# A change to a kernel

A Trainium2 kernel in raw Bass. Each change is traced through the code before it is run; then its result is given, and at the end why.

## The inputs

From the reference program:

~~~python
D_MODEL = 1024
BATCH = 1
SEQ = 1024
DEPTH = 1
ATT_HEADS = 16
ATT_HEAD_DIM = 64
KV_LATENT = 128
IDX_HEADS = 8
IDX_DIM = 64
TOPK_MAX = 256
Q_BLOCK = 128
REL_BUCKETS = 32
REL_MAX_DIST = 128
SSM_INNER = 2 * D_MODEL
SSM_HEAD_DIM = 64
SSM_HEADS = SSM_INNER // SSM_HEAD_DIM
SSM_GROUPS = 4
SSM_HEADS_PER_GROUP = SSM_HEADS // SSM_GROUPS
SSM_STATE = 128
SSM_CONV = 4
SSM_CHUNK = 128
SSM_XBC = SSM_INNER + 2 * SSM_GROUPS * SSM_STATE
FFN_DIM = 2816
FFN_CONV = 3
EPS = 1e-6
IN_SPLITS = (
    ATT_HEADS * ATT_HEAD_DIM,
    KV_LATENT,
    IDX_HEADS * IDX_DIM,
    IDX_DIM,
    IDX_HEADS,
    SSM_INNER,
    SSM_XBC,
    SSM_HEADS,
    D_MODEL,
    D_MODEL,
)
IN_COLS = sum(IN_SPLITS)
MEM_TOKENS = 256
ROPE_THETA = 10000.0
RMS_EPS = 1e-6
NEG_INF = -1e30
MLA_HEADS = 8
Q_LORA = 256
KV_LORA = 128
MLA_NOPE = 64
MLA_ROPE = 32
MLA_QK = MLA_NOPE + MLA_ROPE
MLA_V = 64
MLA_W = MLA_HEADS * MLA_V
DIFF_HEADS = 4
DIFF_D = 32
DIFF_V = 2 * DIFF_D
MEM_HEADS = 4
def setup_inputs(seed=0):
    out = dict(first_inputs(seed))
    for name, value in second_inputs(seed + 1).items():
        if name != "x":
            out[name + "_2"] = value
    return out
def setup_inputs(seed=0):
    import zlib
    import numpy as np
    out = dict(_drawn_inputs(seed))
    spreads = {}
    factors = {'kv_norm': 5.002,
     'conv_ssm_b': 6.474,
     'conv_ffn_b': 7.479,
     'norm_g_2': 8.0,
     'mla_q_norm_g_2': 8.0,
     'mla_kv_norm_g_2': 8.0,
     'mla_qn_g_2': 8.0,
     'mla_kn_g_2': 8.0,
     'diff_qn_g_2': 8.0,
     'diff_kn_g_2': 8.0,
     'diff_lambda_2': 3.97,
     'diff_subln_g_2': 8.0,
     'mem_norm_g_2': 8.0,
     'mem_qn_g_2': 8.0,
     'mem_kn_g_2': 8.0}
    for name, (base, spread) in spreads.items():
        noise = np.random.default_rng([zlib.crc32(name.encode()), seed]).standard_normal(out[name].shape)
        drawn = base * np.exp(spread * noise) if base else spread * noise
        out[name] = __import__('jax').numpy.asarray(drawn.astype(out[name].dtype))
    for name, factor in factors.items():
        out[name] = (out[name] * factor).astype(out[name].dtype)
    return out
~~~

## The kernel

This version passes the check below. Parts that the changes do not touch are left out, as marked.

~~~python
import itertools
import math
from contextlib import ExitStack
import numpy as np
import concourse.bass as bass
from concourse import mybir
F32 = mybir.dt.float32
BF16 = mybir.dt.bfloat16
I32 = mybir.dt.int32
F32R = mybir.dt.float32r
ALU = mybir.AluOpType
ACT = mybir.ActivationFunctionType
AX = mybir.AxisListType
P = 128
S = 1024
D = 1024
TT = S // P
KT = D // P
EPS = 1e-6
HEADS, HD = 16, 64
LAT = 128
IDXH = 8
TOPK = 256
INNER = 2048
SSMH = 32
GROUPS = 4
HPG = SSMH // GROUPS
CONV = 4
FFN = 2816
FT = FFN // P
XT = (INNER + 2 * GROUPS * 128) // P
O_Q, O_C, O_QI, O_KI, O_WI, O_Z, O_X, O_DT, O_GA, O_GS = (
    0, 1024, 1152, 1664, 1728, 1736, 3784, 6856, 6888, 7912)
BUCKETS, REL_MAX = 32, 128
MEMT = 256
MLAH, NOPE, ROPE, MQK = 8, 64, 32, 96
DH, DD = 8, 32
MEMH = 4
LAM0 = 0.8 - 0.6 * math.exp(-0.3 * 0)
THETA = 10000.0
BIG = 1e30
LOW, TAKEN, SPLIT = -3e38, -3.4e38, -3.2e38
Kf = 1024
W_SLOTS = 8
EXTRA_SLOTS = (12, 13, 14, 15)
def bucket_table():
    n = np.maximum(255 - np.arange(384), 0)
    exact = BUCKETS // 2
    large = exact + (np.log(np.maximum(n, 1).astype(np.float32) / exact)
                     / math.log(REL_MAX / exact) * (BUCKETS - exact)).astype(np.int32)
    b = np.where(n < exact, n, np.minimum(large, BUCKETS - 1))
    out = (b[None, :] == np.arange(BUCKETS)[:, None]).astype(np.float32)
    out[BUCKETS - 1] -= 1.0
    return out
def hybrid_two_blocks(nc, t):
    ctx = ExitStack()
    with ctx:
        def sb(name, shape, dt=F32):
            return ctx.enter_context(nc.sbuf_tensor(name, shape, dt))
        def sem(name):
            return ctx.enter_context(nc.semaphore(name))
        arena_at = -(-nc.sbuf_base // 32) * 32
        arena = sb("arena", [P, 49 * Kf])
        rounded_tiles = {}
        def rounded(off):
            if off not in rounded_tiles:
                rounded_tiles[off] = nc.alloc_sbuf_tensor_at(f"rounded{off}", [P, Kf], F32R,
                                                             offset=arena_at + int(off * Kf) * 4)
            return rounded_tiles[off][:, :]
        def at(off, *shape):
            o, n = int(off * Kf), int(np.prod(shape))
            v = arena[:, o:o + n]
            if len(shape) == 2:
                v = v.rearrange("p (a b) -> p a b", b=shape[1])
            if len(shape) == 3:
                v = v.rearrange("p (a b c) -> p a b c", b=shape[1], c=shape[2])
            return v
# ... lines 78 to 80 left out
        after = scan[:, 1, :]
# ... lines 82 to 97 left out
        negmax4, rsum4, rinv4 = [[stat[:, 98 + 12 * m + 4 * n:102 + 12 * m + 4 * n] for n in range(3)] for m in range(3)]
# ... lines 99 to 104 left out
        ROWS = [("dt_bias", r_dtb), ("a_log", r_alog), ("d_skip", r_dskip),
# ... lines 106 to 108 left out
        COLS = [("conv_ssm_w", 0, 0, CONV * XT), ("conv_ssm_b", 0, 96, XT), ("norm_mix", 0, 120, KT),
# ... lines 110 to 112 left out
        COL_ROWS = [128, 88, 88, 44]
        N_CONSTS = len(COLS) + 4
        def dram(name, shape):
            return nc.dram_tensor(name, shape, F32, kind="Internal").ap()
# ... lines 117 to 123 left out
        psum = ctx.enter_context(nc.psum_tensor("psum", [P, 8, 512], F32))
# ... lines 125 to 129 left out
        tile_of, before = {}, {}
        def bank(name, n=1, place=None):
            b = place if place is not None else turn[0] if turn[0] + n <= 8 else 0
            turn[0] = (b + n) % 8
            before[name] = owner[b:b + n]
            used[b] += 1
            owner[b:b + n] = [(b, used[b])] * n
            tile_of[name] = (b, used[b], n)
            return psum_of(name)
        def psum_of(name):
            b, _, n = tile_of[name]
            return psum[:, b, :] if n == 1 else psum[:, b:b + n, :].rearrange("p a b -> p (a b)")
        def full(name):
            return filled[tile_of[name][0]]
        def completed(name):
            return filled[tile_of[name][0]], tile_of[name][1]
        def empty(name):
            return evacuated[tile_of[name][0]]
        def written(name):
            return evacuated[tile_of[name][0]], tile_of[name][1] + 1
        def vacated(name, k=0):
            b, count = before[name][k]
            return evacuated[b], count + 1
        wslot_in = [sem(f"wslot_in{i}") for i in range(W_SLOTS + len(EXTRA_SLOTS))]
        weights_split = sem("weights_split")
        weights, slot_count = {}, [0] * len(wslot_in)
        slot_user, next_slot = [None] * len(wslot_in), [0]
        order = []
        split_order = []
        spent_by = {}
        def slot_at(i):
            return 41 + i if i < W_SLOTS else EXTRA_SLOTS[i - W_SLOTS]
        def weight(name, pieces, gate=0, split=False, extra=None):
# ... lines 163 to 169 left out
            base = at(slot_at(i), Kf)
            slot_count[i] += 16 * len(pieces)
            weights[name] = (i, slot_count[i])
            order.append((name, i, earlier, [(base[:, 0:f * g].rearrange("p (a b) -> p a b", b=g)[:, :, lo:hi], src)
# ... lines 174 to 176 left out
        def loaded(name):
            i, count = weights[name]
            return wslot_in[i], count
        def weight_at(name, n):
            base = at(slot_at(weights[name][0]), Kf)
            return base[:, 0:(Kf // n) * n].rearrange("p (a b) -> p a b", b=n)
        def split(name):
            return weights_split, split_order.index(name) + 1
        def parts_at(name, n):
            i = weights[name][0]
            return [rounded(slot_at(s))[:, 0:(Kf // n) * n].rearrange("p (a b) -> p a b", b=n) for s in (i + 1, i)]
        def kp(ap):
            return ap.rearrange("(k p) n -> p k n", p=P)
        w_in = kp(t["w_in"][0])
        w_in2 = kp(t["w_in_2"][0])
        def w_cols(name, w, k0, kn, lo, n, gate=0, split=False):
            weight(name, [(kn, n, 0, n, w[:, k0:k0 + kn, lo:lo + n])], gate, split)
        def w_wide(name, w, kn, lo, n, gate=0, split=False):
            for k in range(0, kn, 2):
                w_cols((name, k), w, k, 2, lo, n, gate, split)
# ... lines 197 to 199 left out
        C_N = LAT + IDXH + SSMH
# ... lines 201 to 275 left out
        gate_in = sem("gate_in")
        merged_ready = sem("merged_ready")
        rows_spent = sem("rows_spent")
        resid = sem("resid")
        x1_out = sem("x1_out")
        silu_made = sem("silu_made")
        high_made = sem("high_made")
        parts_made = sem("parts_made")
        mem_in = sem("mem_in")
        nf_in = sem("nf_in")
        x3_out = sem("x3_out")
        pos_in = sem("pos_in")
        dn_spent = sem("dn_spent")
        angle = sem("angle")
        trig = sem("trig")
        w_small_in = sem("w_small_in")
        heads_ready = sem("heads_ready")
        sq_ready = sem("sq_ready")
        sq_made = sem("sq_made")
        maximum2 = sem("maximum2")
        exp2_ready = sem("exp2_ready")
        sums2_ready = sem("sums2_ready")
        second_scaled = sem("second_scaled")
        probs2_ready = sem("probs2_ready")
        probs4_ready = sem("probs4_ready")
        stack_high = sem("stack_high")
        stack_ready = sem("stack_ready")
        uk_doubled = sem("uk_doubled")
        out_done = sem("out_done")
        hT = at(0, KT, S)
        x_tok = at(8, TT, D)
        hs = at(16, 2, D)
        qT = at(8, KT, S)
        attT = qT
        zbuf = at(37.5, 4, 512)
        qiT, kiT = at(18, 4, S), at(22, S)
        ckvT = at(24, LAT * TT)
        score_off = {}
        o = 0
        for i in range(2, TT):
            score_off[i] = o
            o += (i + 1) * P
        scores = at(25, o)
        negmask = arena[:, int(29.25 * Kf):int(29.25 * Kf) + o // 2].bitcast(BF16)
        biasT = at(31.3125, HEADS, 256)
        ukT, uvT = at(35.3125, D), at(36.3125, D)
        row_stage = at(37.5, 4, P)
        onehot, relb = at(38, 384), at(38.5, HEADS)
        bias_row = at(38.75, 384 // 2 * 2)
# ... lines 325 to 332 left out
        PT_STEP = 384
# ... lines 334 to 337 left out
        def pT1_columns(u, b):
            d = b - 4 * (u["i"] // 4)
            start = (2048 + d * PT_STEP if u["i"] >= 4 else d * PT_STEP) if d >= 0 else b * 512
            return pT1[u["i"] // 4] + start / Kf
# ... lines 342 to 344 left out
        def xbc_at(j):
            return xsT[:, j, :] if j < 16 else bT[:, j - 16, :] if j < 20 else cT[:, j - 20, :]
# ... lines 347 to 368 left out
        act_parts = [[[rounded(off + n) for n in range(2)] for off in offs]
                     for offs in ((12, 14), (8, 38))]
        memx, memT, memkv, kmT = (at(8, 2, D), at(10, KT, MEMT), at(40, 2, 512),
                                   scan[:, :, :].rearrange("p (a c) b -> p a (c b)", a=2))
        nfb = at(12, D)
# ... lines 374 to 394 left out
        def chain(name, col, width, by_act=False):
            stat_n[name] = len(stat_n) + 1
            stat_at[name] = (col, width)
        for i in range(TT):
# ... lines 399 to 429 left out
        def high(name):
            return high_made, part_order.index(name) + 1
        def parts(name):
            return parts_made, part_order.index(name) + 1
        def down_step(c, k):
            return c * (FT - 1) + k + 1
        def stat_of(name, k=None):
            col, width = stat_at[name]
            return stat[:, col:col + width] if k is None else stat[:, col + k:col + k + 1]
        def rooted(name):
            return rstd_ready, stat_n[name]
        def bc(ap, n, axis=2):
            shape = list(ap.shape)
            return ap.unsqueeze(axis).broadcast_to(shape[:axis] + [n] + shape[axis:])
        block = ctx.enter_context(nc.Block())
        def chunks(n):
            return [(lo, min(n, lo + 512)) for lo in range(0, n, 512)]
        def unit(ph, i, nk, q, k, v, **more):
            return dict(ph=ph, i=i, nk=nk, q=q, k=k, v=v, **more)
        units1 = []
        for h in range(HEADS):
            for i in range(TT):
                r, j = 64 * (h % 2), h // 2
                units1.append(unit(
# ... lines 454 to 456 left out
                    mask=strip[:, (7 - i) * P:S] if i < 2 else negmask[:, score_off[i]:score_off[i] + (i + 1) * P]))
        N1 = len(units1)
        units2 = []
        for j in range(MLAH // 2):
            for i in range(TT):
                units2.append(dict(
                    ph="m", j=j, i=i, nk=i + 1, lanes=(0, 1), sums=True,
                    q=[qTm[0:MQK, 2 * j + m, i * P:(i + 1) * P] for m in range(2)],
                    k=lambda m, lo, hi, j=j: kTm[0:MQK, 2 * j + m, lo:hi],
                    v=lambda m, b, j=j: vM[:, b, (2 * j + m) * 64:(2 * j + m) * 64 + 64]))
        N_MLA = len(units2)
        for j in range(DH // 4):
            for i in range(TT):
                for h in (2 * j, 2 * j + 1):
                    units2.append(dict(
                        ph="d", j=j, i=i, nk=i + 1, h=h, lanes=(h % 2,), sums=h % 2 == 1,
                        q=[pB[64 * (h % 2) + 32 * m:64 * (h % 2) + 32 * m + 32, i, j * P:(j + 1) * P] for m in range(2)],
                        k=lambda m, lo, hi, h=h, j=j: pB[64 * (h % 2) + 32 * m:64 * (h % 2) + 32 * m + 32, lo // P:hi // P,
                                                         256 + j * P:256 + (j + 1) * P],
                        v=lambda m, b, j=j: pB[:, b, 512 + (2 * j + m) * 64:512 + (2 * j + m) * 64 + 64]))
        N_DIFF = len(units2)
        for j in range(MEMH // 2):
            for i in range(1, TT, 2):
                units2.append(dict(
                    ph="e", j=j, i=i, nk=2, lanes=(0, 1), sums=True,
                    q=[[pB[64 * m:64 * m + 64, i - 1 + n, 768 + j * P:768 + (j + 1) * P] for n in range(2)] for m in range(2)],
                    k=[kmT[64 * m:64 * m + 64, j, :] for m in range(2)],
                    v=lambda m, b, j=j: memkv[:, b, 256 + (2 * j + m) * 64:256 + (2 * j + m) * 64 + 64]))
        N2 = len(units2)
        def sweep_of(u):
            return "PV", u["ph"], u["h"], u["i"] // 4
        sweeps1 = [n for n, u in enumerate(units1) if u["i"] % 4 == 3]
        T_LAG1, PV_LAG1 = 4, 6
# ... lines 490 to 494 left out
        def lag2(n):
            return 2 if n < N_MLA else 3
        turned_at = {n + lag2(n): n for n in range(N2)}
        summed_at = {n + lag2(n) + 1: n for n, u in enumerate(units2) if u["i"] % 2 and u["sums"]}
        pair_end = {j: max(s for s, n in summed_at.items() if units2[n]["ph"] == "d" and units2[n]["j"] == j) + 1
                    for j in range(2)}
        STEPS2 = max(N2 + lag2(N2 - 1) + 3, pair_end[1] + 8)
        def summed(n):
            u = units2[n]
            return "PV", u["ph"], u["j"], u["i"] // 2
        def same_area(n):
            u = units2[n]
            done = [m for m in summed_at.values() if m < n and summed(m) != summed(n)
                    and units2[m]["i"] // 2 % 2 == u["i"] // 2 % 2]
            return summed(max(done)) if done else None
        def probs_of(n):
            return probs2[n % 2 if n < N_MLA else 2 + n % 4]
        def held_by(n):
            m = n - 2 if n < N_MLA else n - 4
            return m if m >= 0 and (n < N_MLA) == (m < N_MLA) else None
        def pT2_at(u, m, b):
            return pT2[u["i"] // 2 % 2][m] + b * 256 / Kf
        def scores2_bank(n):
            return (0, 4) if units2[n]["nk"] > 4 else (2 * (n % 2), 2)
        def scores2_of(n):
            return psum_of(("S2", n)).rearrange("p (m k) -> p m k", m=2)
        turned_probs = list(itertools.accumulate(len(u["lanes"]) for u in units2[:N_DIFF]))
        def last_group(u):
            return (u["nk"] - 1) // 4
        def end_phase(eng):
            eng.drain()
            eng.sem_inc(phase_done, 1)
        @block.tensor
        def _(pe):
            def mm(out, lhsT, rhs, start=True, stop=True):
                return pe.matmul(out, lhsT, rhs, start=start, stop=stop)
            def tr(out, src):
                n = src.shape[0]
                return pe.transpose(out, src, ident[0:n, 0:n])
            def four(name, blocks, place=None):
                out = bank(name, 1, place)
                pe.wait_ge(*vacated(name))
                for n, src in enumerate(blocks):
                    last = tr(out[:, n * P:(n + 1) * P], src)
                last.then_inc(full(name), 1)
            def stationary_weights(name, wnames, xT, both=False):
                for wn in wnames:
                    pe.wait_ge(*loaded(wn))
                if both:
                    out2 = bank(name, 2)
                    pe.wait_ge(*vacated(name))
                    pe.wait_ge(*vacated(name, 1))
                for half in range(2):
# ... lines 548 to 553 left out
                    for wn in wnames:
                        w = weight_at(wn, P)
                        for k in range(8):
                            last = mm(out, w[:, k, :], xT[:, n, half * 512:half * 512 + 512],
                                      n == 0, n == 8 * len(wnames) - 1)
                            n += 1
                    if not both:
# ... lines 561 to 565 left out
            def three(out, whigh, wlow, xhigh, xlow, first, last):
                mm(out, whigh, xlow, first, False)
                mm(out, whigh, xhigh, False, False)
                return mm(out, wlow, xhigh, False, last)
            def stationary_parts(name, wnames, xhigh, xlow, key=None, n0=0):
# ... lines 571 to 576 left out
                for wn in wnames:
                    wh, wl = parts_at(wn, P)
                    for k in range(8):
                        if key is not None:
                            pe.wait_ge(*parts((key, n0 + n)))
                        for lo in (0, 512):
                            last = three(out2[:, lo:lo + 512], wh[:, k, :], wl[:, k, :], xhigh[n0 + n][:, lo:lo + 512],
                                         xlow[n0 + n][:, lo:lo + 512], n == 0, n == 8 * len(wnames) - 1)
                        n += 1
                last.then_inc(full(name), 1)
# ... lines 587 to 621 left out
            def norm_tiles(key, src, n0, tiles, before=None):
                for tt in tiles:
                    pe.wait_ge(scaled, n0 + tt + 1)
                    for half in range(2):
                        four((key, tt, half), [src[:, tt % 2, (4 * half + n) * P:(4 * half + n + 1) * P] for n in range(4)])
# ... lines 627 to 675 left out
            def keys_twice(h):
                out = bank(("kk", h), 2)
                pe.wait_ge(*vacated(("kk", h)))
                pe.wait_ge(*vacated(("kk", h), 1))
                pe.wait_ge(uk_doubled, h + 1)
                for lo, hi in chunks(S):
                    last = mm(out[:, lo:hi], uk_twice[h % 2], ckvT[:, lo:hi])
                last.then_inc(full(("kk", h)), 1)
# ... lines 684 to 689 left out
            for s in range(STEPS1):
# ... lines 691 to 704 left out
                if s in turned_at1:
                    n = turned_at1[s]
                    u = units1[n]
                    probs = probs1[n % len(probs1)]
                    pe.wait_ge(probs_ready, n + 1)
                    for grp in range(last_group(u) + 1):
# ... lines 711 to 744 left out
            def ssd_carry(c, g):
                here = slice(c * P, (c + 1) * P)
                pe.wait_ge(*written(("st", c - 1, g)))
                out = bank(("yo", c, g))
                pe.wait_ge(*vacated(("yo", c, g)))
                mm(out, cT[:, g, here], state[:, g * 512:(g + 1) * 512]).then_inc(full(("yo", c, g)), 1)
# ... lines 751 to 764 left out
            NG = TT * GROUPS
# ... lines 766 to 896 left out
            def scores2(n):
                u, name = units2[n], ("S2", n)
                place, banks = scores2_bank(n)
                bank(name, banks, place)
                for k in range(banks):
                    pe.wait_ge(*vacated(name, k))
                out = scores2_of(n)
                if u["ph"] == "e":
                    for k in range(2):
                        for m in range(2):
                            last = mm(out[:, m, k * MEMT:(k + 1) * MEMT], u["q"][m][k], u["k"][m])
                else:
                    for lo, hi in chunks(u["nk"] * P):
                        for m in range(2):
                            last = mm(out[:, m, lo:hi], u["q"][m], u["k"](m, lo, hi))
                last.then_inc(full(name), 1)
            turns = 0
            for s in range(STEPS2):
                if s < N_MLA:
                    scores2(s)
                if s in turned_at:
                    n = turned_at[s]
                    u = units2[n]
                    for m in u["lanes"]:
                        probs = probs_of(n)[m if u["ph"] != "d" else 1]
                        if u["ph"] == "e":
                            pe.wait_ge(probs4_ready, 2 * (n - N_DIFF) + m + 1)
                            four(("T2", n, m, 0), [probs[:, (2 * k + b) * P:(2 * k + b + 1) * P] for b in range(2) for k in range(2)],
                                 4 + turns % 3)
                            turns += 1
                            continue
                        pe.wait_ge(probs2_ready, turned_probs[n] - len(u["lanes"]) + u["lanes"].index(m) + 1)
                        for grp in range(last_group(u) + 1):
                            four(("T2", n, m, grp), [probs[:, b * P:(b + 1) * P] for b in range(4 * grp, min(4 * grp + 4, u["nk"]))],
                                 4 + turns % 3)
                            turns += 1
                if s in summed_at:
                    n = summed_at[s]
                    u, name = units2[n], summed(n)
                    pe.wait_ge(*written(("T2", n, 1, last_group(u))))
                    out = bank(name, 1, 7)
                    pe.wait_ge(*vacated(name))
                    for b in range(u["nk"]):
                        lo = P if b == u["i"] and u["ph"] != "e" else 0
                        for m in range(2):
                            last = mm(out[64 * m:64 * m + 64, lo:256], u["v"](m, b), at(pT2_at(u, m, b) + lo / Kf, 256 - lo),
                                      b == 0, b == u["nk"] - 1)
                    last.then_inc(full(name), 1)
                if N_MLA <= s < N2:
                    scores2(s)
                for j in range(2):
# ... lines 948 to 964 left out
        def _(sp):
            def row_ap(name):
                a = t[name][0] if len(t[name].shape) > 1 else t[name]
                return a.rearrange("(k p) -> k p", p=P) if len(a.shape) == 1 else a.rearrange("j (k p) -> (j k) p", p=P)
            for name, m, r0, n in COLS:
                sp.dma_start(row_stage[r0:r0 + n, m, :], row_ap(name)).then_inc(consts_in, 16)
# ... lines 971 to 981 left out
            def relative_bias():
                sp.wait_ge(*written("bias"))
                src = bias_row[0:HEADS, :].unsqueeze(1).broadcast_to([HEADS, P, 384])
                sp.dma_start(bias_d, src).then_inc(bias_out, 16)
                sp.wait_ge(bias_out, 16)
                src = bass.AP(bias_d.tensor, P - 1, [[384 - 1, P], [P * 384, HEADS], [1, 256]])
                sp.dma_start(biasT, src).then_inc(bias_in, 16)
            def gate_rows():
                sp.wait_ge(phase_done, 4 * 3)
                for c in range(TT):
                    if c:
                        sp.wait_ge(gated, GROUPS * c)
                    sp.dma_start(zc, z_d[c * P:(c + 1) * P, :]).then_inc(z_in, 16)
            def branch_inputs():
                sp.wait_ge(*completed(("so", 0, KT - 1)))
                sp.dma_start(attTd.rearrange("p k s -> p (k s)"), attT_d).then_inc(back_in[1], 16)
            def tokens_again():
                sp.wait_ge(phase_done, 4 * 1)
                sp.dma_start(hT.rearrange("p k s -> p (k s)"), hT_d).then_inc(back_in[0], 16)
            def residual():
                sp.wait_ge(*completed(("ao", KT - 1)))
                sp.dma_start(x1E, t["x"][0].rearrange("(a p) n -> p a n", p=P)).then_inc(x_again, 16)
            def mla_weights():
                sp.wait_ge(phase_done, 4 * 8)
                sp.dma_start(wuq, kp(t["w_uq_2"][0])).then_inc(w_small_in, 16)
                sp.dma_start(wukv, t["w_ukv_2"][0]).then_inc(w_small_in, 16)
# ... lines 1008 to 1025 left out
        def _(pool):
            def power(*names):
                for name in names:
                    pool.wait_ge(mean_ready, stat_n[name])
                    v = stat_of(name)
                    pool.tensor_tensor(out=v, in0=v, in1=neghalf[:, 0:1].broadcast_to(list(v.shape)),
                                       op=ALU.pow).then_inc(rstd_ready, 1)
            def split_weights(*names):
                for name in names:
                    n = 416 if name[0] == ("in2", 0) else P
                    raw = weight_at(name, n)
                    high_part, low_part = parts_at(name, n)
                    pool.wait_ge(*loaded(name))
                    pool.tensor_copy(high_part, raw)
                    pool.drain()
                    pool.tensor_tensor(out=low_part, in0=raw, in1=high_part.bitcast(F32),
                                       op=ALU.subtract).then_inc(weights_split, 1)
# ... lines 1043 to 1075 left out
            NG = TT * GROUPS
# ... lines 1077 to 1124 left out
                if n >= 2:
                    power(("h3", n - 2))
            split_weights((("in2", 0), 6))
            split_weights(*[(("in2", 1), k) for k in range(0, 8, 2)])
            power("cc")
            split_weights(*[(("in2", 2), k) for k in range(0, 8, 2)])
            split_weights(*[("z2", j) for j in range(4)])
            power("dd")
            split_weights(*[("z2", j) for j in range(4, KT)])
            power("mqm")
            end_phase(pool)
            for tt in range(TT):
                power(("mq", tt), ("mk", tt))
            end_phase(pool)
            pool.wait_ge(phase_done, 4 * 9)
            for n in range(N_MLA, N2):
                if n == N_MLA + 24:
                    power(("sub", 0))
                u, c = units2[n], 2 * n
                pool.wait_ge(sums2_ready, n + 1)
                if u["ph"] == "d":
                    p1 = probs_of(n)[1][:, 0:u["nk"] * P]
                    pool.tensor_scalar(p1, p1, rinv[:, c % 8 + 1:c % 8 + 2], lam[:, 4:5], ALU.mult, ALU.mult).then_inc(second_scaled, 1)
                else:
                    for m in range(2):
                        for k in range(2):
                            p = probs_of(n)[m][:, k * MEMT:(k + 1) * MEMT]
                            ins = pool.tensor_scalar(p, p, rinv4[n % 3][:, 2 * m + k:2 * m + k + 1], None, ALU.mult)
                        ins.then_inc(probs4_ready, 1)
            power(("sub", 1))
            split_weights(*[(("o2", 0), k) for k in (0, 2)])
            end_phase(pool)
            pool.wait_ge(phase_done, 4 * 10)
            split_weights(*[(("o2", 0), k) for k in (4, 6)])
            split_weights(*[(("o2", 1), k) for k in range(0, 8, 2)])
        @block.scalar
        def _(act):
            def copy(out, name, src=None, func=ACT.Copy, scale=1.0):
                act.wait_ge(*completed(name))
                src = psum_of(name) if src is None else src
                act.activation(out, src, func, scale=scale).then_inc(empty(name), 1)
            def high_part(out, src):
                return act.activation(out, src, ACT.Copy).then_inc(high_made, 1)
            def square_sum(name, src, junk, k=None):
                act.drain()
                ins = act.activation(junk, src, ACT.Square, accum_out=stat_of(name, k))
                return ins
            def scale_tile(name, key, src, buf, tt, first=False):
                if not first and tt >= 2:
                    act.wait_ge(*completed((key, tt - 2, 1)))
                act.wait_ge(*rooted(name))
                r = stat_of(name)
                act.activation(buf[:, tt % 2, :], src, ACT.Copy, scale=r).then_inc(scaled, 1)
# ... lines 1178 to 1229 left out
            for n in range(2 * KT):
# ... lines 1231 to 1236 left out
                if n == 11:
                    act.wait_ge(dt_steps, 1)
                    act.activation(dtmp[1], dtmp[0], ACT.Exp, scale=-1.0)
                    act.wait_ge(rows_in, 16 * len(ROWS))
                    act.activation(r_alog, r_alog, ACT.Exp).then_inc(dt_steps, 1)
                    act.wait_ge(dt_steps, 3)
# ... lines 1243 to 1247 left out
            def stack_highs(h):
                r, j = 64 * (h % 2), h // 2
                act.wait_ge(*completed(("kk", h)))
                act.activation(kshi[h % 2], psum_of(("kk", h)), ACT.Copy)
                act.activation(qstack[h % 2][r:r + 64, :], qT[r:r + 64, j, :], ACT.Copy).then_inc(stack_high, 1)
            stack_highs(0)
            for s in range(STEPS1):
                if s in stacked_at1:
                    stack_highs(stacked_at1[s])
                if s < N1:
                    u = units1[s]
                    act.wait_ge(*written(("S", s)))
                    p = probs1[s % len(probs1)][:, 0:u["nk"] * P]
                    act.activation(p, p, ACT.Exp, scale=-1.0, bias=negmax[:, s % 4:s % 4 + 1],
                                   accum_out=rsum[:, s % 8:s % 8 + 1]).then_inc(exp_ready, 1)
# ... lines 1263 to 1297 left out
            NG = TT * GROUPS
            for n in range(NG + 4):
# ... lines 1300 to 1312 left out
                if 0 <= m < NG:
                    cc, gg = m // GROUPS, m % GROUPS
                    act.wait_ge(gated, m + 1)
                    ins = square_sum(("ssd", cc), yb[cc % 2][:, gg * 512:(gg + 1) * 512], junk, gg)
                    if gg == GROUPS - 1:
                        ins.then_inc(squared, 1)
                if n >= 6 and (n - 6) % GROUPS == 0:
                    cc = (n - 6) // GROUPS
                    act.wait_ge(*rooted(("ssd", cc)))
                    for gg in range(GROUPS):
                        y = yb[cc % 2][:, gg * 512:(gg + 1) * 512]
                        ins = act.activation(y, y, ACT.Copy, scale=stat_of(("ssd", cc), gg))
                    ins.then_inc(ynorm, 1)
                if n >= 7 and (n - 7) % GROUPS == 0:
                    cc = (n - 7) // GROUPS
                    for q in range(4):
                        act.wait_ge(*completed(("yt", cc, q)))
                        src = psum_of(("yt", cc, q))
                        for m in range(4):
                            ins = act.activation(yT[:, 4 * q + m, cc * P:(cc + 1) * P], src[:, m * P:(m + 1) * P], ACT.Copy,
                                                 scale=cols[:, 1, 4 * q + m:4 * q + m + 1])
                        ins.then_inc(empty(("yt", cc, q)), 1)
            end_phase(act)
            act.wait_ge(phase_done, 4 * 4)
            def gate_again(n):
                act.dma_start(gate, gate_d[n // KT, n % KT]).then_inc(gate_in, 16)
# ... lines 1339 to 1481 left out
            for s in range(STEPS2):
# ... lines 1483 to 1497 left out
                if s < N2:
                    u = units2[s]
                    if u["ph"] == "e":
                        act.wait_ge(maximum2, s + 1)
                        for m in range(2):
                            held = held_by(s)
                            if m in units2[held]["lanes"] or m == 1:
                                act.wait_ge(*completed(("T2", held, m if m in units2[held]["lanes"] else 0, last_group(units2[held]))))
                            for k in range(2):
                                c = 2 * m + k
                                ins = act.activation(probs_of(s)[m][:, k * MEMT:(k + 1) * MEMT],
                                                     scores2_of(s)[:, m, k * MEMT:(k + 1) * MEMT], ACT.Exp, scale=-1.0,
                                                     bias=negmax4[s % 3][:, c:c + 1], accum_out=rsum4[s % 3][:, c:c + 1])
                        ins.then_inc(exp2_ready, 1)
                        act.drain()
                        act.sem_inc(empty(("S2", s)), 1)
                    else:
                        for m in range(2):
# ... lines 1516 to 1521 left out
                            ins = act.activation(p, p, ACT.Exp, scale=-1.0, bias=negmax[:, c % 4:c % 4 + 1],
                                                 accum_out=rsum[:, c % 8:c % 8 + 1])
                        ins.then_inc(exp2_ready, 1)
                for j in range(2):
                    if s == pair_end[j]:
# ... lines 1527 to 1534 left out
        def _(dve):
            def tt_(out, a, b, op):
                return dve.tensor_tensor(out=out, in0=a, in1=b, op=op)
            def stt(out, a, scalar, b, op0, op1):
                return dve.scalar_tensor_tensor(out=out, in0=a, scalar=scalar, in1=b, op0=op0, op1=op1)
            def mean(name, n):
                v = stat_of(name)
                dve.tensor_scalar(v, v, 1.0 / n, EPS, ALU.mult, ALU.add).then_inc(mean_ready, 1)
            def heads(ap, n):
                return ap.rearrange("p (h c) -> p h c", h=n)
            def with_gain(key, dst, m, col, tiles):
                for tt in tiles:
                    for half in range(2):
                        dve.wait_ge(*completed((key, tt, half)))
                        src = psum_of((key, tt, half)).rearrange("p (a b) -> p a b", b=P)
                        g = cols[:, m, col + 4 * half:col + 4 * half + 4]
                        tt_(dst[:, 4 * half:4 * half + 4, tt * P:(tt + 1) * P], src, bc(g, P), ALU.mult).then_inc(empty((key, tt, half)), 1)
            def low_part(name, out, src, high_part):
                dve.wait_ge(*high(name))
                return tt_(out, src, high_part.bitcast(F32), ALU.subtract).then_inc(parts_made, 1)
# ... lines 1555 to 1558 left out
            for m, r in enumerate(COL_ROWS):
                ins = dve.tensor_copy(cols[:, m, 0:r], src[:, m * P:m * P + r])
            ins.then_inc(empty("cols"), 1)
            dve.wait_ge(*completed("bias"))
            dve.tensor_copy(bias_row[0:HEADS, :], psum_of("bias")[0:HEADS, 0:384]).then_inc(empty("bias"), 1)
# ... lines 1564 to 1604 left out
            for i, sc in enumerate(score_rows, 2):
                dve.tensor_scalar(negmask[:, score_off[i]:score_off[i] + (i + 1) * P], sc, SPLIT, BIG, ALU.is_gt, ALU.mult)
            dve.wait_ge(rows_in, 16 * len(ROWS))
            f0, f1, f2, f3 = dtmp
            tt_(dt, craw[:, :, LAT + IDXH:LAT + IDXH + SSMH], bc(r_dtb, TT, 1), ALU.add)
# ... lines 1610 to 1638 left out
            def stack_lows(h):
                r, j = 64 * (h % 2), h // 2
                other = 64 - r
                q_high = qstack[h % 2][r:r + 64, :].bitcast(F32)
                dve.wait_ge(stack_high, h + 1)
                tt_(kslo[h % 2], psum_of(("kk", h)), kshi[h % 2].bitcast(F32), ALU.subtract).then_inc(empty(("kk", h)), 1)
                tt_(qstack[h % 2][other:other + 64, :], qT[r:r + 64, j, :], q_high, ALU.subtract).then_inc(stack_ready, 1)
# ... lines 1646 to 1682 left out
            for j in range(XT):
# ... lines 1684 to 1687 left out
                for m in (2, 1, 0):
                    dve.drain()
                    ins = stt(a[:, 3 - m:S], u[:, 0:S - 3 + m], cols[:, 0, m * XT + j:m * XT + j + 1], a[:, 3 - m:S],
                              ALU.mult, ALU.add)
                ins.then_inc(empty(("xc", j)), 1)
            end_phase(dve)
            dve.wait_ge(phase_done, 4 * 3)
            NG = TT * GROUPS
# ... lines 1696 to 1709 left out
            def ssd_carry(c, g):
                dve.wait_ge(*written(("ea", c)))
                dve.wait_ge(*completed(("yo", c, g)))
                y = heads(psum_of(("yo", c, g)), HPG)
                tt_(y, y, bc(decay_out[:, c % 2, HPG * g:HPG * (g + 1)], 64), ALU.mult)
                dve.drain()
                y = yb[c % 2][:, g * 512:(g + 1) * 512]
                tt_(y, y, psum_of(("yo", c, g)), ALU.add).then_inc(empty(("yo", c, g)), 1)
            def ssd_mix(n):
                c, g = n // GROUPS, n % GROUPS
                dve.wait_ge(decay_made, n + 1)
                e, m = heads(psum_of(("sg", c, g)), HPG), heads(mix[n % 2], HPG)
                tail = e[:, :, P - 1:P].broadcast_to([P, HPG, 64])
                if c < TT - 1:
                    if n >= 2:
                        dve.wait_ge(*completed(("st", (n - 2) // GROUPS, (n - 2) % GROUPS)))
                    tt_(heads(xds[n % 2], HPG), heads(xdt[c % 2][:, g * 512:(g + 1) * 512], HPG), tail, ALU.mult)
                    dve.drain()
                tt_(m, e, bc(cbm[c % 2][:, g * P:(g + 1) * P], HPG, 1), ALU.mult).then_inc(empty(("sg", c, g)), 1)
# ... lines 1729 to 1782 left out
            def add_to(x, key, c, tt):
                part = x[:, tt, c * 512:(c + 1) * 512]
                dve.wait_ge(*completed((key, c, tt)))
                tt_(part, part, psum_of((key, c, tt)), ALU.add).then_inc(empty((key, c, tt)), 1)
# ... lines 1787 to 1801 left out
            def gate_times_value(j):
                dve.wait_ge(silu_made, j + 1)
                tt_(actT[:, j, :], actT[:, j, :], accF[j % 2], ALU.mult)
            for j in range(FT):
                pair = [(actT[:, j, :], ("ug", j), j), (accF[j % 2], ("uv", j), FT + j)]
                for a, name, ch in pair:
# ... lines 1808 to 1813 left out
                    for m in (1, 0):
                        if m == 0:
                            dve.drain()
                        ins = stt(a[:, 2 - m:S], u[:, 0:S - 2 + m], cols[:, 2, 44 * m + ch:44 * m + ch + 1], a[:, 2 - m:S],
                                  ALU.mult, ALU.add)
                    ins.then_inc(empty(name), 1)
            dve.drain()
            gate_times_value(FT - 1)
# ... lines 1822 to 1849 left out
            for tt in range(2):
                ins = tt_(km[:, tt], km[:, tt], bc(r_mkn, 4, 1), ALU.mult)
            ins.then_inc(sq_ready, 1)
            dve.wait_ge(pos_in, 96)
            dve.tensor_scalar(head_gain[:, 0:1], head_gain[:, 0:1], -MQK ** -0.5, None, ALU.mult)
# ... lines 1855 to 1926 left out
            def rotate(x, tt, n, tmp):
                c = cosb[:, tt, :].unsqueeze(1).unsqueeze(1).broadcast_to([P, n, 2, 16])
                s = sinb[:, tt, :].unsqueeze(1).unsqueeze(1).broadcast_to([P, n, 2, 16])
                tm = tmp[:, 0:n * 32].rearrange("p (h a c) -> p h a c", a=2, c=16)
                tt_(tm, x, s, ALU.mult)
                tt_(x, x, c, ALU.mult)
                dve.drain()
                tt_(x[:, :, 0, :], x[:, :, 0, :], tm[:, :, 1, :], ALU.subtract)
                return tt_(x[:, :, 1, :], x[:, :, 1, :], tm[:, :, 0, :], ALU.add)
# ... lines 1936 to 1968 left out
            for tt in range(TT):
                q = heads(pB[:, tt, 768:1024], 4)
                ins = tt_(q, q, bc(r_mqn, 4, 1), ALU.mult)
            ins.then_inc(heads_ready, 1)
            dve.drain()
            end_phase(dve)
            def head_squares(tt):
                for n, (key, name, w) in enumerate((("mq", ("uq", tt), MQK), ("mk", ("ukv", tt), 128))):
                    squares = psum_of(name)[:, 0:MLAH * w].rearrange("p (h c) -> p h c", c=w)[:, :, 0:MQK]
                    dve.wait_ge(sq_made, 2 * tt + n + 1)
                    dve.reduce_sum(stat_of((key, tt)), squares, axis=AX.X).then_inc(empty(name), 1)
                    dve.drain()
                    mean((key, tt), MQK)
# ... lines 1982 to 1997 left out
            for s in range(STEPS2):
                if s - 1 in summed_at:
                    u = units2[summed_at[s - 1]]
                    name = summed(summed_at[s - 1])
                    here = slice(256 * (u["i"] // 2), 256 * (u["i"] // 2) + 256)
                    dve.wait_ge(*completed(name))
                    o = psum_of(name)[:, 0:256]
                    if u["ph"] == "d":
                        dve.tensor_copy(odT[:, u["j"], here], o).then_inc(empty(name), 1)
                    else:
                        z = zT[:, u["j"] + (6 if u["ph"] == "e" else 0), here]
                        tt_(z, o, z, ALU.mult).then_inc(empty(name), 1)
                for j in range(2):
                    sums = stat_of(("sub", j))
                    if s == pair_end[j] + 3:
                        dve.wait_ge(*completed(("ss", j)))
                        dve.tensor_copy(sums, psum_of(("ss", j))[:, 0:2 * TT]).then_inc(empty(("ss", j)), 1)
                        dve.drain()
                        mean(("sub", j), 64)
                    if s == pair_end[j] + 5:
                        dve.wait_ge(*rooted(("sub", j)))
                        dve.tensor_copy(rs_wide[:, j, :, :].rearrange("p a (h c) -> p (a h) c", c=64),
                                        bc(sums, 64)).then_inc(sub_spread, 1)
                    if s == pair_end[j] + 7:
                        for half in range(2):
                            name, here = ("sr", j, half), slice(512 * half, 512 * half + 512)
                            dve.wait_ge(*completed(name))
                            stt(odT[:, j, here], psum_of(name), sub_gain, odT[:, j, here],
                                ALU.mult, ALU.mult).then_inc(empty(name), 1)
                            dve.drain()
                            tt_(zT[:, 4 + j, here], zT[:, 4 + j, here], odT[:, j, here], ALU.mult)
                if 1 <= s <= N2:
                    n = s - 1
                    u, c = units2[n], 2 * n
                    dve.wait_ge(exp2_ready, n + 1)
                    if u["ph"] == "e":
                        dve.reciprocal(rinv4[n % 3], rsum4[n % 3]).then_inc(sums2_ready, 1)
                    else:
                        dve.reciprocal(rinv[:, c % 8:c % 8 + 2], rsum[:, c % 8:c % 8 + 2]).then_inc(sums2_ready, 1)
                    if u["ph"] == "m":
                        dve.drain()
                        for m in range(2):
                            p = probs_of(n)[m][:, 0:u["nk"] * P]
                            dve.tensor_scalar(p, p, rinv[:, (c + m) % 8:(c + m) % 8 + 1], None, ALU.mult).then_inc(probs2_ready, 1)
                if s < N2:
                    u, name = units2[s], ("S2", s)
                    w = u["nk"] * P
                    dve.wait_ge(*completed(name))
                    if u["ph"] == "e":
                        dve.tensor_reduce(negmax4[s % 3], psum_of(name).rearrange("p (a b) -> p a b", b=MEMT),
                                          axis=AX.X, op=ALU.min).then_inc(maximum2, 1)
                    else:
                        held = held_by(s)
                        for m in range(2):
                            c = 2 * s + m
                            if held is not None and (u["ph"] == "m" or m == 1):
                                lane = m if u["ph"] == "m" else units2[held]["lanes"][0]
                                dve.wait_ge(*completed(("T2", held, lane, last_group(units2[held]))))
                            ins = dve.tensor_tensor_reduce(
                                out=probs_of(s)[m][:, 0:w], in0=scores2_of(s)[:, m, 0:w], in1=strip[:, (7 - u["i"]) * P:S],
                                scale=1.0, scalar=3e38, op0=ALU.add, op1=ALU.min, accum_out=negmax[:, c % 4:c % 4 + 1])
                            ins.then_inc(maximum2 if m == 0 else empty(name), 1)
                if 2 <= s <= N2 + 1 and units2[s - 2]["ph"] == "d":
                    n = s - 2
                    u, c = units2[n], 2 * n
                    p0, p1 = [p[:, 0:u["nk"] * P] for p in probs_of(n)]
                    dve.wait_ge(second_scaled, n - N_MLA + 1)
                    stt(p1, p0, rinv[:, c % 8:c % 8 + 1], p1, ALU.mult, ALU.add).then_inc(probs2_ready, 1)
            end_phase(dve)
            dve.wait_ge(phase_done, 4 * 10)
# ... lines 2068 to 2073 left out
_INS = ["x", "rel_bias", "norm_mix", "w_in", "kv_norm", "w_uk", "w_uv", "conv_ssm_w", "conv_ssm_b", "dt_bias",
# ... lines 2075 to 2078 left out
def kernel(**inputs):
    import concourse.bacc as bacc
    from concourse.bass_utils import run_bass_kernel_spmd
    nc = bacc.Bacc("TRN2", target_bir_lowering=False, num_devices=1)
    arrays = {name: np.ascontiguousarray(inputs[name]) for name in _INS}
    arrays["buckets"] = bucket_table()
    t = {name: nc.dram_tensor(f"in_{name}", a.shape, mybir.dt.from_np(a.dtype), kind="ExternalInput").ap()
         for name, a in arrays.items()}
    t["out"] = nc.dram_tensor("out_0", (1, S, D), F32, kind="ExternalOutput").ap()
    hybrid_two_blocks(nc, t)
    r = run_bass_kernel_spmd(nc, [{f"in_{name}": a for name, a in arrays.items()}], core_ids=[0])
    return r.results[0]["out_0"]
~~~

## The check

Each version is built for the chip and then run in the instruction-level simulator with its race detector on. The run must end, and the outputs must be finite and agree with the reference within bounds. A version can fail by a data race, a semaphore race, a deadlock, NaN or inf, wrong values, a read of memory that it has not written, or a refusal by the build. The simulator fills memory that was never written with NaN and refuses most reads of bytes that still belong to an earlier tile. The race detector takes semaphore waits and drains, with what follows from them, as order. Queue order serves between TensorE's matmuls and transposes, except in the row-tile case below; on another engine it does not order a compute instruction's write after an earlier compute instruction's read, whatever the distance. It also counts as data races, when nothing orders them, two engines on one PSUM bank and 32-partition quadrant, reads included; two matmuls from different row tiles of one tiling mode into one bank and quadrant; and two Pool instructions in which different Q7 cores both read or both write the same 16 partitions, the cores being counted from each operand's start partition. A wait on an engine's compute instruction covers its earlier compute instructions. Most reads of SBUF or PSUM bytes last written under another tensor's name are refused, padding included.

## Change 1, to the kernel above

~~~diff
--- before.py
+++ after.py
@@ -518,7 +518,7 @@
             return (0, 4) if units2[n]["nk"] > 4 else (2 * (n % 2), 2)
         def scores2_of(n):
             return psum_of(("S2", n)).rearrange("p (m k) -> p m k", m=2)
-        turned_probs = list(itertools.accumulate(len(u["lanes"]) for u in units2[:N_DIFF]))
+        turned_probs = list(itertools.accumulate(len(u["lanes"]) if u["ph"] != "e" else 1 for u in units2))
         def last_group(u):
             return (u["nk"] - 1) // 4
         def end_phase(eng):
@@ -920,7 +920,10 @@
                     for m in u["lanes"]:
                         probs = probs_of(n)[m if u["ph"] != "d" else 1]
                         if u["ph"] == "e":
-                            pe.wait_ge(probs4_ready, 2 * (n - N_DIFF) + m + 1)
+                            if m == 0:
+                                pe.wait_ge(probs2_ready, turned_probs[n])
+                            else:
+                                pe.wait_ge(probs4_ready, n - N_DIFF + 1)
                             four(("T2", n, m, 0), [probs[:, (2 * k + b) * P:(2 * k + b + 1) * P] for b in range(2) for k in range(2)],
                                  4 + turns % 3)
                             turns += 1
@@ -1146,11 +1149,10 @@
                     p1 = probs_of(n)[1][:, 0:u["nk"] * P]
                     pool.tensor_scalar(p1, p1, rinv[:, c % 8 + 1:c % 8 + 2], lam[:, 4:5], ALU.mult, ALU.mult).then_inc(second_scaled, 1)
                 else:
-                    for m in range(2):
-                        for k in range(2):
-                            p = probs_of(n)[m][:, k * MEMT:(k + 1) * MEMT]
-                            ins = pool.tensor_scalar(p, p, rinv4[n % 3][:, 2 * m + k:2 * m + k + 1], None, ALU.mult)
-                        ins.then_inc(probs4_ready, 1)
+                    for k in range(2):
+                        p = probs_of(n)[1][:, k * MEMT:(k + 1) * MEMT]
+                        ins = pool.tensor_scalar(p, p, rinv4[n % 3][:, 2 + k:3 + k], None, ALU.mult)
+                    ins.then_inc(probs4_ready, 1)
             power(("sub", 1))
             split_weights(*[(("o2", 0), k) for k in (0, 2)])
             end_phase(pool)
@@ -2032,6 +2034,11 @@
                     dve.wait_ge(exp2_ready, n + 1)
                     if u["ph"] == "e":
                         dve.reciprocal(rinv4[n % 3], rsum4[n % 3]).then_inc(sums2_ready, 1)
+                        dve.drain()
+                        for k in range(2):
+                            p = probs_of(n)[0][:, k * MEMT:(k + 1) * MEMT]
+                            ins = dve.tensor_scalar(p, p, rinv4[n % 3][:, k:k + 1], None, ALU.mult)
+                        ins.then_inc(probs2_ready, 1)
                     else:
                         dve.reciprocal(rinv[:, c % 8:c % 8 + 2], rsum[:, c % 8:c % 8 + 2]).then_inc(sums2_ready, 1)
                     if u["ph"] == "m":
~~~

### Trace

1. The hunks in order.
 - Hunk 1: `turned_probs` now runs over all of `units2`, and an "e" unit counts 1.
 - Hunk 2 (PE): for "e" units lane 0 waits on `probs2_ready >= turned_probs[n]` and lane 1 on `probs4_ready >= n - N_DIFF + 1`.
 - Hunk 3 (Pool): only lane 1 of an "e" unit is scaled, with `rinv4[n % 3][:, 2 + k:3 + k]` and one increment of `probs4_ready` per unit.
 - Hunk 4 (DVE): after the "e" reciprocal come a drain, two `tensor_scalar` on `probs_of(n)[0]` and one increment of `probs2_ready`.

2. Sizes. "m" has 4*8 = 32 units, so N_MLA = 32. "d" has 2*8*2 = 32, so N_DIFF = 64. "e" has 2*4 = 8, so N2 = 72. In `turned_probs`, an "m" unit adds 2, giving 64 at n=31. Each "d" unit has one lane, giving 65 at n=32, 95 at n=62 and 96 at n=63. Each "e" unit adds 1: 97 at n=64, 98 at n=65, 104 at n=71. For indices below 64 the list holds the same numbers as before.

3. Pool, hunk 3. The old list gave two increments per unit; the new one gives one. PE waits for 1 at n=64, 4 at n=67 and 8 at n=71, and Pool's totals are 1, 4 and 8. The increment sits on k=1, and a wait on an engine's compute instruction covers its earlier compute instructions, so k=0 is included. Column 2*m+k with m=1 is 2+k. The counts agree.

4. DVE, hunk 4, by itself. `dve.wait_ge(exp2_ready, n + 1)` covers ACT's write of both lanes and of `rsum4`. `rinv4[n % 3]` is written by the reciprocal and used next as a pointer scalar on the same engine. The Trainium skill's VectorE page warns that a same-engine read of a fresh [P,1] statistic is stale without ordering; the added `dve.drain()` lies between them. Pool reads the other columns of `rinv4` after `sums2_ready`, and both sides only read there. Operands are one SBUF tile and a pointer scalar, F32, which VectorE accepts. Nothing here fails alone.

5. Could ACT overwrite a lane too early? At s=68 ACT writes `probs_of(68)`, the buffer of unit 64; `held_by(68)` is 64 and its lanes are (0, 1), so ACT waits for `("T2", 64, 0, 0)` and `("T2", 64, 1, 0)`. PE issues these only after the scaling of each lane. At s=65, held unit 61 has lane 1 only, so lane 0 has no T2 wait; its reader is the DVE `stt` of n=61 at DVE step 63, and ACT waits for `maximum2 >= 66`, an increment from DVE step 65. That orders it.

6. Now the shared counter `probs2_ready`: do its increments come in unit order? Inside DVE step s, the block `if 1 <= s <= N2` treats n = s-1, and the block at the end, `if 2 <= s <= N2 + 1 and units2[s - 2]["ph"] == "d"`, treats n = s-2. "m" and "e" units therefore increment one step after their scores, "d" units two steps after.
 - First boundary: s=32 handles n=31 ("m"), total 64. s=33 adds nothing, since n=32 is "d" in the first block and n=31 is "m" in the last. s=34 handles n=32, total 65 = `turned_probs[32]`. In order.
 - Middle: s=50 handles n=48, total 64+17 = 81 = `turned_probs[48]`.
 - Second boundary: s=64 handles n=62 at its end, total 95. At s=65 the first block has n=64, phase "e": its new `ins.then_inc(probs2_ready, 1)` makes 96. Only at the end of s=65 does `stt(p1, p0, ..., p1, ...)` for n=63 make 97.
 - s=66: unit 65 makes 98 = `turned_probs[65]`; the later ones match up to 104.

7. What does PE do with 96? Unit 63 has `lag2` = 3, so it is turned at PE step 66. It waits `probs2_ready >= turned_probs[n] - 1 + 0 + 1` = 96 and transposes `probs_of(63)[1]`. That total is reached by the scaling of unit 64, which precedes the `stt` that writes `probs_of(63)[1]`. The wait no longer covers that write. Unit 64's own wait, 97, is met by unit 63's `stt`, after unit 64's scaling, so it errs on the safe side.

8. Does another wait of PE cover DVE's `stt` of n=63? Before PE step 66's transposes:
 - `scores2(65)` uses banks 2 and 3, last owned by S2 of unit 63 (banks 0 to 3), emptied by DVE in step 63. `scores2(66)` is issued after the transposes.
 - `four` waits for T2 banks 4 to 6. Units 61, 62 and 63 have two groups each, so the banks of unit 63's two groups were last held by (61, grp 1) and (62, grp 0). DVE's printed loop has no T2 evacuation; ACT's lines 1483 to 1497 are left out and lie before the exp of the same step.
 - Can those ACT copies come late enough to imply the `stt`? At step 67 PE's sum needs `written(("T2", 63, 1, 1))` before it issues `scores2(67)`. ACT's exp of step 67 needs `maximum2 >= 68`, which needs those scores. If T2 copies keep one lag, the lag is therefore at most one step, ahead of that step's exp. The copy for unit 62 is then at ACT step 66 at the latest, when ACT has seen at most `maximum2 >= 66`. That comes from DVE step 65's reduce, which stands before the `stt` in that step.
 - Pool's `second_scaled` for unit 63 only precedes the `stt`, and PE's `probs4_ready` wait first occurs with unit 64.
 No printed wait supplies the order.

9. Is this a semaphore race instead? Both increments come from DVE in queue order, and the threshold is met by a definite one, unit 64's. The fault is that the covered instruction is the wrong one. What is unordered is PE's read of `probs_of(63)[1]` against DVE's write. A deadlock does not follow, because the total of 104 is still reached and every waiter's count is attained. Depending on timing, half-finished probabilities (the second map scaled by lambda, without the first) could be transposed, giving wrong values, but the missing order exists on every schedule.

10. Weighing. Hunks 3 and 4 hold alone, and all "e" waits are satisfied after their data. The fault is at the "d" to "e" boundary: unit 64's increment takes the place of unit 63's. The forecast is a data race on unit 63's probability tile between the TensorE transposes and the VectorE combine; wrong values would rank behind it.

Verdict before the run: it fails with a data race (chance of passing: 4 in 100).

### Result

The version failed with a data race.

~~~text
RaceCondition: Single-core race (core 0)
READ(arena) without proper synchronization with prior op WRITE(arena) which is Pool instruction #582, but this READ is only synchronized with Pool instructions through #581.
Prior Instruction I-17343 :  PL TensorScalarPtr wait:S[sums2_ready]>=64 out=[dt.float32@arena_set+7168:[[50176, 128], [1, 1024]]] in=[dt.float32@arena_set+7168:[[50176, 128], [1, 1024]], dt.float32@rinv_set+7:[[8, 128], [1, 1]], dt.float32@lam_set+4:[[8, 128], [1, 1]]] op0=AluOpType.mult reverse0=False op1=AluOpType.mult reverse1=False apply_transpose=False is_tensor_scalar_addr=False is_scalar_tensor_tensor=False is_tensor_tensor_scan=False negate_second_output=False  update:S[second_scaled]++1
Current Instruction I-14948 :  PE Matmult wait:S[evacuated4]>=195 out=[dt.float32@psum_set+2048:[[4096, 128], [1, 128]]] in=[dt.float32@ident_set:[[128, 128], [1, 128]], dt.float32@arena_set+7168:[[50176, 128], [1, 128]]] start_tensor_calc=True stop_tensor_calc=True is_transpose=True tile_size=(128, 128) tile_position=(0, 0) 
~~~

## Trying a fix

Steps 6 and 7 found this. Pool #582 waits for sums2_ready>=64, so it scales unit 63; PE's count 96 now comes from unit 64, leaving Pool covered only through #581. Unit 64's increment must follow unit 63's stt; moving the scaling restores unit order for every wait.

~~~diff
--- before.py
+++ after.py
@@ -2035,9 +2035,4 @@
                     if u["ph"] == "e":
                         dve.reciprocal(rinv4[n % 3], rsum4[n % 3]).then_inc(sums2_ready, 1)
-                        dve.drain()
-                        for k in range(2):
-                            p = probs_of(n)[0][:, k * MEMT:(k + 1) * MEMT]
-                            ins = dve.tensor_scalar(p, p, rinv4[n % 3][:, k:k + 1], None, ALU.mult)
-                        ins.then_inc(probs2_ready, 1)
                     else:
                         dve.reciprocal(rinv[:, c % 8:c % 8 + 2], rsum[:, c % 8:c % 8 + 2]).then_inc(sums2_ready, 1)
@@ -2071,4 +2066,11 @@
                     dve.wait_ge(second_scaled, n - N_MLA + 1)
                     stt(p1, p0, rinv[:, c % 8:c % 8 + 1], p1, ALU.mult, ALU.add).then_inc(probs2_ready, 1)
+                if 1 <= s <= N2 and units2[s - 1]["ph"] == "e":
+                    n = s - 1
+                    dve.drain()
+                    for k in range(2):
+                        p = probs_of(n)[0][:, k * MEMT:(k + 1) * MEMT]
+                        ins = dve.tensor_scalar(p, p, rinv4[n % 3][:, k:k + 1], None, ALU.mult)
+                    ins.then_inc(probs2_ready, 1)
             end_phase(dve)
             dve.wait_ge(phase_done, 4 * 10)
~~~

At step 65 unit 63's stt now makes 96 and unit 64's scaling 97, matching turned_probs; the total stays 104. The drain still separates reciprocal and scaling. The scaling now follows the reduce of its step, which needs scores PE issues before turning that unit, so no cycle arises. Reuse of rinv4 three units later is ordered through maximum2 and exp2_ready. A fault in left-out lines remains the main risk. Chance of passing: 93 in 100.

The patched version passed the check.

The run confirms the reordered increments under the check; nothing ran on a chip. The patch cures the fault and keeps lane 0's scaling on VectorE. It gives up that scaling's place ahead of the step's reduce, and at step 65 puts it behind the wait on `second_scaled`. "Unit 64's increment must follow unit 63's stt" holds only for the shared counter with these thresholds: a wait of 97 for unit 63 would also cover the `stt`.

## Why change 1 failed

The rule, from the code: where one engine's compute instructions raise a counter by 1 each, a wait for at least N proves the first N increments in that engine's order, whichever unit each belongs to. Before the change only "m" and "d" units raised `probs2_ready`; "e" units used `probs4_ready`. A chip could be harmed too (not run): the Trainium skill's architecture page says engines run in parallel and synchronize only through semaphores, so PE could transpose unfinished probabilities.

The trace in hindsight. The forecast was right. Step 7 decided it, on step 6's counts. The trace named the DVE `stt` as the uncovered write, while the message names Pool's earlier scaling of the same tile; step 7's missed wait leaves both uncovered, and step 8 had noted that `second_scaled` leads only to the `stt`. Step 8 partly rested on ACT lines left out, for the evacuation of the T2 banks. The result settles that doubt: PE's wait on `evacuated4` did not supply the order. The patched version's pass showed no second fault behind the first.

To carry over. When a new producer increments an existing counting semaphore, list the increments in the engine's real issue order, including across boundaries between phases of different lag. Then check that each threshold is reached only at the compute instruction it stands for or at a later compute instruction of that engine.
